# A change to a kernel

A Trainium2 kernel in Tile for eight cores. Each change is traced through the code before it is run; then its result is given, and at the end why.

## The reference

~~~python
import jax, jax.numpy as jnp
from jax import lax
import numpy as np
D_MODEL = 1024
BATCH = 1
SEQ = 512
DEPTH = 1
CHUNK = 64
Q_BLOCK = 128
GLA_HEADS = 4
GLA_DK = 64
GLA_DV = 128
GLA_LOWRANK = 16
GLA_TAU = 16.0
FOX_HEADS = 8
FOX_HD = 64
D_FF = 2816
CONV_W = 3
EPS = 1e-6
GLA_WIDTH = GLA_HEADS * GLA_DV
FOX_WIDTH = FOX_HEADS * FOX_HD
IN_SPLITS = (GLA_HEADS * GLA_DK, GLA_HEADS * GLA_DK, GLA_WIDTH, GLA_WIDTH, GLA_LOWRANK,
             FOX_WIDTH, FOX_WIDTH, FOX_WIDTH, FOX_HEADS, D_MODEL, D_MODEL)
IN_COLS = sum(IN_SPLITS)
IN_OFFSETS = tuple(int(v) for v in np.cumsum(IN_SPLITS)[:-1])
kernel_name = 'hybrid_gla_fox_convffn_block'
def rmsnorm(x, g):
    xf = x.astype(jnp.float32)
    y = xf * lax.rsqrt(jnp.mean(xf * xf, axis=-1, keepdims=True) + EPS)
    return (y * g.astype(jnp.float32)).astype(x.dtype)
def gla_chunked(q, k, v, log_a):
    B, S, H, dk = q.shape
    dv = v.shape[-1]
    n = S // CHUNK
    def blocks(t):
        return t.astype(jnp.float32).reshape(B, n, CHUNK, H, t.shape[-1]).transpose(0, 3, 1, 2, 4)
    qc, kc, vc, la = blocks(q), blocks(k), blocks(v), blocks(log_a)
    b = jnp.cumsum(la, axis=3)
    q_e = qc * jnp.exp(b)
    k_e = kc * jnp.exp(-b)
    causal = jnp.tril(jnp.ones((CHUNK, CHUNK), dtype=bool))
    scores = jnp.where(causal, jnp.einsum('bhnld,bhnmd->bhnlm', q_e, k_e), 0.0)
    o_intra = jnp.einsum('bhnlm,bhnmv->bhnlv', scores, vc)
    b_last = b[:, :, :, -1:, :]
    chunk_kv = jnp.einsum('bhnld,bhnlv->bhndv', kc * jnp.exp(b_last - b), vc)
    decay = jnp.exp(b_last[:, :, :, 0, :])
    def step(state, inp):
        dec, kv = inp
        return dec[..., None] * state + kv, state
    _, prev = lax.scan(step, jnp.zeros((B, H, dk, dv), jnp.float32),
                       (jnp.moveaxis(decay, 2, 0), jnp.moveaxis(chunk_kv, 2, 0)))
    prev = jnp.moveaxis(prev, 0, 2)
    o = o_intra + jnp.einsum('bhnld,bhndv->bhnlv', q_e, prev)
    return o.transpose(0, 2, 3, 1, 4).reshape(B, S, H, dv).astype(v.dtype)
def fox_attention(q, k, v, log_f):
    B, S, H, d = q.shape
    scale = d ** -0.5
    qh, kh, vh = (t.transpose(0, 2, 1, 3) for t in (q, k, v))
    c = jnp.cumsum(log_f.astype(jnp.float32), axis=1).transpose(0, 2, 1)
    outs = []
    for i in range(S // Q_BLOCK):
        lo, hi = i * Q_BLOCK, (i + 1) * Q_BLOCK
        logits = jnp.einsum('bhqd,bhkd->bhqk', qh[:, :, lo:hi], kh[:, :, :hi]).astype(jnp.float32) * scale
        logits = logits + c[:, :, lo:hi, None] - c[:, :, None, :hi]
        mask = jnp.arange(hi)[None, :] <= jnp.arange(lo, hi)[:, None]
        p = jax.nn.softmax(jnp.where(mask, logits, -jnp.inf), axis=-1)
        outs.append(jnp.einsum('bhqk,bhkd->bhqd', p.astype(v.dtype), vh[:, :, :hi]))
    return jnp.concatenate(outs, axis=2).transpose(0, 2, 1, 3)
def causal_dwconv(u, w, bias):
    S = u.shape[1]
    up = jnp.pad(u, ((0, 0), (CONV_W - 1, 0), (0, 0)))
    out = bias
    for j in range(CONV_W):
        out = out + w[j] * up[:, j:j + S]
    return out
def hybrid_layer(x, norm_mix_g, w_in, gla_alpha_w2, gla_alpha_b, gla_out_norm_g,
                 fox_forget_b, fox_q_norm_g, fox_k_norm_g, gate_b, w_gla_branch,
                 w_fox_branch, w_out, norm_ffn_g, w_up, conv_w, conv_b, w_down):
    B, S, _ = x.shape
    h = rmsnorm(x, norm_mix_g)
    gq, gk, gv, gr, glr, fq, fk, fv, ff, g_gla, g_fox = jnp.split(h @ w_in, IN_OFFSETS, axis=-1)
    log_a = jax.nn.log_sigmoid(glr @ gla_alpha_w2 + gla_alpha_b) / GLA_TAU
    o_gla = gla_chunked(gq.reshape(B, S, GLA_HEADS, GLA_DK) * (GLA_DK ** -0.5),
                        gk.reshape(B, S, GLA_HEADS, GLA_DK),
                        gv.reshape(B, S, GLA_HEADS, GLA_DV),
                        log_a.reshape(B, S, GLA_HEADS, GLA_DK))
    o_gla = rmsnorm(o_gla, gla_out_norm_g.reshape(GLA_HEADS, GLA_DV)).reshape(B, S, GLA_WIDTH) * jax.nn.silu(gr)
    fqh = rmsnorm(fq.reshape(B, S, FOX_HEADS, FOX_HD), fox_q_norm_g)
    fkh = rmsnorm(fk.reshape(B, S, FOX_HEADS, FOX_HD), fox_k_norm_g)
    log_f = jax.nn.log_sigmoid(ff + fox_forget_b)
    o_fox = fox_attention(fqh, fkh, fv.reshape(B, S, FOX_HEADS, FOX_HD), log_f).reshape(B, S, FOX_WIDTH)
    y = jax.nn.sigmoid(g_gla + gate_b[0]) * (o_gla @ w_gla_branch) \
        + jax.nn.sigmoid(g_fox + gate_b[1]) * (o_fox @ w_fox_branch)
    x = x + y @ w_out
    a, val = jnp.split(rmsnorm(x, norm_ffn_g) @ w_up, 2, axis=-1)
    a = causal_dwconv(a, conv_w, conv_b)
    return x + (jax.nn.gelu(a) * val) @ w_down
def setup_float32(seed: int = 0) -> dict:
    key = jax.random.key(0)
    ks = jax.random.split(key, 20)
    L = DEPTH
    nrm = jax.random.normal
    return {
        'x': nrm(ks[0], (BATCH, SEQ, D_MODEL), jnp.float32),
        'norm_mix_g': 1.0 + 0.02 * nrm(ks[1], (L, D_MODEL), jnp.float32),
        'w_in': nrm(ks[2], (L, D_MODEL, IN_COLS), jnp.float32) * D_MODEL ** -0.5,
        'gla_alpha_w2': nrm(ks[3], (L, GLA_LOWRANK, GLA_HEADS * GLA_DK), jnp.float32) * GLA_LOWRANK ** -0.5,
        'gla_alpha_b': 0.1 * nrm(ks[4], (L, GLA_HEADS * GLA_DK), jnp.float32),
        'gla_out_norm_g': 1.0 + 0.02 * nrm(ks[5], (L, GLA_WIDTH), jnp.float32),
        'fox_forget_b': 3.0 + nrm(ks[6], (L, FOX_HEADS), jnp.float32),
        'fox_q_norm_g': 1.0 + 0.02 * nrm(ks[7], (L, FOX_HD), jnp.float32),
        'fox_k_norm_g': 1.0 + 0.02 * nrm(ks[8], (L, FOX_HD), jnp.float32),
        'gate_b': 0.1 * nrm(ks[9], (L, 2, D_MODEL), jnp.float32),
        'w_gla_branch': nrm(ks[10], (L, GLA_WIDTH, D_MODEL), jnp.float32) * GLA_WIDTH ** -0.5,
        'w_fox_branch': nrm(ks[11], (L, FOX_WIDTH, D_MODEL), jnp.float32) * FOX_WIDTH ** -0.5,
        'w_out': nrm(ks[12], (L, D_MODEL, D_MODEL), jnp.float32) * D_MODEL ** -0.5,
        'norm_ffn_g': 1.0 + 0.02 * nrm(ks[13], (L, D_MODEL), jnp.float32),
        'w_up': nrm(ks[14], (L, D_MODEL, 2 * D_FF), jnp.float32) * D_MODEL ** -0.5,
        'conv_w': nrm(ks[15], (L, CONV_W, D_FF), jnp.float32) * CONV_W ** -0.5,
        'conv_b': 0.02 * nrm(ks[16], (L, D_FF), jnp.float32),
        'w_down': nrm(ks[17], (L, D_FF, D_MODEL), jnp.float32) * D_FF ** -0.5,
        'norm_final_g': 1.0 + 0.02 * nrm(ks[18], (D_MODEL,), jnp.float32),
    }
def reference_float32(x, norm_mix_g, w_in, gla_alpha_w2, gla_alpha_b, gla_out_norm_g,
              fox_forget_b, fox_q_norm_g, fox_k_norm_g, gate_b, w_gla_branch,
              w_fox_branch, w_out, norm_ffn_g, w_up, conv_w, conv_b, w_down, norm_final_g):
    for l in range(DEPTH):
        x = hybrid_layer(x, norm_mix_g[l], w_in[l], gla_alpha_w2[l], gla_alpha_b[l], gla_out_norm_g[l],
                         fox_forget_b[l], fox_q_norm_g[l], fox_k_norm_g[l], gate_b[l], w_gla_branch[l],
                         w_fox_branch[l], w_out[l], norm_ffn_g[l], w_up[l], conv_w[l], conv_b[l], w_down[l])
    return rmsnorm(x, norm_final_g)
_drawn_inputs = setup_float32
def setup_float32(seed=0):
    import zlib
    import numpy as np
    out = dict(_drawn_inputs(seed))
    spreads = {}
    factors = {'norm_mix_g': 3.38,
     'gla_alpha_b': 3.805,
     'gla_out_norm_g': 8.0,
     'fox_q_norm_g': 8.0,
     'fox_k_norm_g': 8.0,
     'gate_b': 3.737,
     'norm_ffn_g': 11.284,
     'conv_b': 16.702,
     'norm_final_g': 8.444}
    for name, (base, spread) in spreads.items():
        noise = np.random.default_rng([zlib.crc32(name.encode()), seed]).standard_normal(out[name].shape)
        drawn = base * np.exp(spread * noise) if base else spread * noise
        out[name] = __import__('jax').numpy.asarray(drawn.astype(out[name].dtype))
    for name, factor in factors.items():
        out[name] = (out[name] * factor).astype(out[name].dtype)
    return out
def setup_inputs():
    return {k: jnp.asarray(v).astype(jnp.bfloat16) for k, v in setup_float32(0).items()}
def reference(**inputs):
    out = reference_float32(**{k: v.astype(jnp.float32) for k, v in inputs.items()})
    return jax.tree.map(lambda v: v.astype(jnp.bfloat16), out)
~~~

## The kernel

This version passes the check below.

~~~python
import numpy as np
from concourse import bass, mybir
from concourse.libnrt import CoreAddress, get_dma_mask_from_physical, logical_to_physical_core_id
from concourse.masks import make_identity
FP = mybir.dt.float32
BF = mybir.dt.bfloat16
U8 = mybir.dt.uint8
AF = mybir.ActivationFunctionType
ALU = mybir.AluOpType
ENG = mybir.EngineType
GROUPS = [list(range(8))]
ALL8 = ("core_a", "core_b", "hbm")
PAIRS = ("core_a", "core_b")
EPS = 1e-6
FT = (128, 128, 96)
def input_shard_spec():
    return {
        "x": (None, ALL8, None),
        "gla_alpha_w2": (None, None, PAIRS),
        "gla_alpha_b": (None, PAIRS),
        "gla_out_norm_g": (None, PAIRS),
        "fox_forget_b": (None, ALL8),
        "conv_w": (None, None, ALL8),
        "conv_b": (None, ALL8),
    }
def kernel(tc, ins, outs):
    nc = tc.nc
    out = outs[0]
    act = nc.scalar.activation
    vec = nc.vector
    pool = nc.gpsimd
    mm = nc.tensor.matmul
    ld = nc.sync.dma_start
    la = nc.scalar.dma_start
    with (
        tc.sbuf_pool(name="sb", bufs=1) as sb,
        tc.psum_pool(name="ps", bufs=8) as pp,
        tc.manual_schedule(engines={ENG.PE, ENG.SP, ENG.Pool, ENG.DVE, ENG.Activation}),
    ):
        def T(name, shape, dt=BF):
            return sb.tile(shape, dt, name=name)
        def F32(cols=512, parts=128):
            t = sb.tile([128, 512], FP, name="f32", tag="f32", bufs=11)
            return t[:parts, 0:cols]
        def PS(shape=(128, 512), dt=FP):
            return pp.tile(list(shape), dt, name="bank", tag="bank")
        evx = T("evx", [128, 2, 4, 8, 64])
        evgate = [T(f"evgate{i}", [128, 8, 64]) for i in range(2)]
        evg = T("evg", [128, 8, 64])
        evs = T("evs", [64, 8, 128])
        evf = T("evf", [128, 8, 64])
        evh = T("evh", [128, 4, 8, 2, 64])
        evhg = T("evhg", [128, 8, 512])
        evr = T("evr", [128, 8, 64], FP)
        evu = [T(f"evu{i}", [128, 8, 128]) for i in range(3)]
        fin = T("fin", [128, 8, 518], mybir.dt.uint16)
        outst = T("outst", [128, 4, 2, 512])
        wrm = T("wrm", [128, 512])
        vec.memset(wrm[:], 1.0)
        xsl = T("xsl", [64, 1024])
        ld(out=xsl[:], in_=ins["x"][0])
        nc.scalar.preload_act_table_set("abs_reciprocal_sqrt_and_small")
        cg = T("cg", [8, 128])
        la(out=cg[:], in_=ins["norm_mix_g"].rearrange("o (k p) -> (o k) p", p=128))
        wi = ins["w_in"][0].rearrange("(k p) c -> p k c", p=128)
        wff = T("wff", [128, 8, 81])
        la(out=wff[:, :, 65:81], in_=wi[:, :, 1536:1552])
        ident = T("ident", [128, 128])
        make_identity(nc, ident[:])
        w2d = T("w2d", [17, 64])
        pid = nc.sync.partition_id()
        hp = pid // 2
        def wload(dst, off, n):
            return ld(out=dst, in_=wi[:, :, bass.ds(off, n)])
        col = lambda a: a.rearrange("o p -> p o")
        wgv = T("wgv", [128, 8, 128])
        wgqk = T("wgqk", [128, 8, 128])
        wfqk = T("wfqk", [128, 8, 128])
        wgr = T("wgr", [128, 8, 128])
        wgt = T("wgt", [128, 8, 256])
        c1 = T("c1", [128, 3])
        cgate = T("cgate", [128, 2])
        c2 = T("c2", [12, 128])
        c2a = T("c2a", [8, 128])
        pmask = T("pmask", [128, 3], FP)
        par = np.zeros((2, 128, 3), np.float32)
        par[0, 0:64, 0] = 1.0
        par[1, 64:128, 0] = 1.0
        par[0, :, 1] = 1.0
        par[1, :, 2] = 1.0
        ptab = nc.inline_tensor(par, name="parity")
        wload(wfqk[:, :, 0:64], pid * 64 + 1552, 64)
        wload(wfqk[:, :, 64:128], pid * 64 + 2064, 64)
        wload(wff[:, :, 1:65], pid * 64 + 2576, 64)
        wload(wff[:, :, 0:1], pid + 3088, 1)
        wfb = T("wfb", [128, 4, 1024])
        wgb = T("wgb", [128, 4, 1024])
        wo = T("wo", [128, 8, 1024])
        vec.memset(c2[:], 0.0)
        wu = T("wu", [128, 8, 2, 352])
        def load_rest(first):
            gated(wload(wgqk[:, :, 0:64], hp * 64, 64), first)
            wload(wgqk[:, :, 64:128], hp * 64 + 256, 64)
            wload(wgv[:], hp * 128 + 512, 128)
            ld(out=pmask[:], in_=ptab[bass.ds(pid % 2, 1), :, :].rearrange("o p f -> (o p) f"))
            wload(wgr[:], hp * 128 + 1024, 128)
            ld(out=cgate[:], in_=ins["gate_b"][0].rearrange("g c -> (g c)")[bass.ds(pid * 256, 256)].rearrange("(i p) -> p i", p=128))
            wload(wgt[:], pid * 256 + 3096, 256)
            ld(out=c2a[:], in_=ins["norm_ffn_g"].rearrange("o (k p) -> (o k) p", p=128))
            ld(out=wfb[:], in_=ins["w_fox_branch"][0].rearrange("(k p) c -> p k c", p=128))
            load_wgb(0)
            load_wgb(1)
            load_wo(0, 1)
        def load_wgb(h):
            return ld(out=wgb[:, 2 * h:2 * h + 2], in_=ins["w_gla_branch"][0].rearrange("(k p) c -> p k c", p=128)[:, 2 * h:2 * h + 2])
        def load_c2():
            for i in range(3):
                ld(out=c2[3 * i:3 + 3 * i, :FT[i]], in_=ins["conv_w"][0, :, i * 128:i * 128 + FT[i]])
                ld(out=c2[9 + i:10 + i, :FT[i]], in_=ins["conv_b"][:, i * 128:i * 128 + FT[i]])
        def load_wo(a, n):
            v = slice(a, a + 2 * n - 1, 2)
            return ld(out=wo[:, v], in_=ins["w_out"][0].rearrange("(k p) c -> p k c", p=128)[:, v])
        def load_wu(j, lo=0, hi=352):
            wuv = ins["w_up"][0].rearrange("(k p) c -> p k c", p=128)
            return ld(out=wu[:, :, j, lo:hi], in_=wuv[:, :, bass.ds(pid * 352 + j * 2816 + lo, hi - lo)])
        wd = T("wd", [128, 3, 8, 512])
        wdv = ins["w_down"][0].rearrange("(r f) c -> f r c", r=8)
        gz = T("gz", [128, 512])
        def load_gz():
            ld(out=gz[:], in_=ins["norm_final_g"].rearrange("(o c) -> o c", o=1)[:, bass.ds((pid % 2) * 512, 512)].to_broadcast([128, 512]))
        def gated(i, first):
            tc.add_manual_dep(i.ins, first.ins.name, mybir.DependencyInfo(mybir.DependencyClass.Sync, mybir.DependencyReason.DATA), reason="dma turn")
        def load_wd(i, first=None, rs=slice(0, 8), lo=0, hi=512):
            op = ld(out=wd[:FT[i], i, rs, lo:hi], in_=wdv[i * 128:i * 128 + FT[i], rs, bass.ds((pid % 2) * 512 + lo, hi - lo)])
            if first is not None:
                gated(op, first)
        pc = T("pc", [128, 4], FP)
        vec.memset(pc[:, 0:1], EPS)
        vec.memset(pc[0:64, 1:2], 1.0)
        vec.memset(pc[64:128, 1:2], -1.0)
        vec.memset(pc[0:64, 2:3], float(np.log(0.125)))
        vec.memset(pc[64:128, 2:3], 0.0)
        epsc = pc[:, 0:1]
        ones = T("ones", [128, 128])
        vec.memset(ones[:], 1.0)
        blk2 = T("blk2", [128, 128])
        vec.memset(blk2[:], 0.0)
        vec.memset(blk2[0:64, 0:64], 1.0)
        vec.memset(blk2[64:128, 64:128], 1.0)
        zer = T("zer", [128, 128])
        vec.memset(zer[:], 0.0)
        scb = T("scb", [128, 2, 128])
        vec.memset(scb[:], 0.0)
        glrT = T("glrT", [17, 256])
        vec.memset(glrT[:], 1.0)
        gmf = T("gmf", [128, 128])
        pool.affine_select(gmf[:], blk2[:], [[1, 128]], ALU.is_ge, 0.0, base=0, channel_multiplier=-1)
        um = T("um", [128, 128])
        pool.affine_select(um[:], ones[:], [[1, 128]], ALU.is_ge, 0.0, base=0, channel_multiplier=-1)
        tri = T("tri", [128, 128])
        pool.affine_select(tri[:], zer[:], [[-1, 128]], ALU.is_ge, 1e30, base=0, channel_multiplier=1)
        ublk = T("ublk", [128, 128], FP)
        vec.tensor_scalar(ublk[:], gmf[:], -1.0 / 16, None, op0=ALU.mult)
        gm = T("gm", [128, 2, 128], U8)
        vec.tensor_copy(gm[:], gmf[:].unsqueeze(1).to_broadcast([128, 2, 128]))
        sendg = T("sendg", [128, 2, 256])
        pool.memset(sendg[:], 0.0)
        cgf = T("cgf", [128, 8], FP)
        c2f = T("c2f", [128, 12], FP)
        g2f = T("g2f", [128, 8], FP)
        s3 = lambda a: a.rearrange("p (s t) -> p s t", t=64)
        kb = lambda c: c.unsqueeze(2).to_broadcast([128, c.shape[1], 64])
        shared = [evx[:], evgate[0][:], evgate[1][:], evg[:], evs[:], evf[:], evh[:], evr[:], fin[:]] + [e[:] for e in evu]
        with (
            tc.collective(replica_groups=GROUPS, shared_outs=shared, sems=23) as cc,
        ):
            def bcast(i, dst, src, **kw):
                inc = cc.remote_dma_broadcast_einops(dst, src, remote_sem=cc.sems[i], **kw)
                cc.wait_inc(cc.sems[i], inc, acquire=[dst])
            def a2a(i, dst, src):
                bcast(i, dst, src, rearrange="R p S f -> S p R f")
            def ag(i, dst, src):
                bcast(i, dst, src, repeat="R p f -> S p R f")
            wbank = PS()
            def warm(n, cols=512, p=None):
                p = PS() if p is None else p
                for _ in range(n):
                    mm(p[:, 0:cols], lhsT=wrm[:, 0:128], rhs=wrm[:, 0:cols], start=True, stop=True)
            warm(4, p=wbank)
            warm(1, 256, p=wbank)
            pcg = PS([128, 8], BF)
            nc.tensor.transpose(pcg[:], cg[:], ident[0:8, 0:8])
            pxs = [PS([128, 4, 64], BF), PS([128, 4, 64], BF)]
            for k in range(8):
                nc.tensor.transpose(pxs[k // 4][:, k % 4, :], xsl[:, k * 128:(k + 1) * 128], ident[0:64, 0:64])
            warm(1, p=wbank)
            st = T("st", [64, 4], FP)
            junk = T("junk", [64, 2, 512])
            act(junk[:, 0], xsl[:, 0:512], AF.Square, accum_out=st[:, 0:1])
            vec.tensor_tensor_reduce(junk[:, 1], xsl[:, 512:1024], xsl[:, 512:1024], 1.0 / 1024, EPS, ALU.mult, ALU.add, accum_out=st[:, 1:2])
            vec.tensor_copy(cgf[:], pcg[:])
            act(st[:, 3:4], st[:, 0:1], AF.Abs_reciprocal_sqrt, bias=st[:, 1:2], scale=1.0 / 1024)
            nc.scalar.preload_act_table_set("natural_log_exp_and_others")
            la(out=w2d[0:16, :], in_=ins["gla_alpha_w2"][0])
            la(out=w2d[16:17, :], in_=ins["gla_alpha_b"][0:1, :])
            la(out=c1[:, 0:1], in_=ins["fox_forget_b"][0:1, :].to_broadcast([128, 1]))
            la(out=c1[0:64, 1:2], in_=col(ins["fox_q_norm_g"]))
            la(out=c1[64:128, 1:2], in_=col(ins["fox_k_norm_g"]))
            la(out=c1[:, 2:3], in_=col(ins["gla_out_norm_g"]))
            xg = T("xg", [128, 8, 64], FP)
            vec.tensor_tensor(xg[:, 0:4], pxs[0][:], kb(cgf[:, 0:4]), op=ALU.mult)
            dgx = T("dgx", [64, 64])
            vec.tensor_scalar(dgx[:], ident[0:64, 0:64], st[:, 3:4], None, op0=ALU.mult)
            vec.tensor_tensor(xg[:, 4:8], pxs[1][:], kb(cgf[:, 4:8]), op=ALU.mult)
            prs = PS([128, 64])
            mm(prs[:], lhsT=ones[0:64], rhs=dgx[:], start=True, stop=True)
            hs = T("hs", [128, 2, 4, 64])
            for q in range(4):
                h, a = q // 2, 2 * (q % 2)
                hs_op = vec.tensor_tensor(hs[:, h, a:a + 2], xg[:, 2 * q:2 * q + 2], prs[:].unsqueeze(1).to_broadcast([128, 2, 64]), op=ALU.mult)
                bcast((0, 1, 18, 15)[q], evx[:, h, a:a + 2], hs[:, h, a:a + 2], repeat="R p k t -> S p k R t")
            load_rest(hs_op)
            pdv = nc.vector.partition_id()
            half_dve = (pdv % 2) * 256
            res_dve = (pdv % 2) * 2048 + (pdv // 2) * 256
            xs = T("xs", [128, 8, 64])
            for h in range(2):
                vec.tensor_copy(xs[:, 4 * h:4 * h + 4], pxs[h][:])
            hk = lambda k: evx[:, k // 4, k % 4].rearrange("p r t -> p (r t)")
            hkt = lambda k, t: hk(k)[:, t * 128:(t + 1) * 128]
            warm(3, p=wbank)
            ppe = nc.tensor.partition_id()
            half_pe = (ppe % 2) * 256
            even_pe = (ppe // 2) * 256
            warm(4, p=wbank)
            hx = lambda k: hk(k)[:, bass.ds(half_pe, 256)]
            hxt = lambda k, t: hk(k)[:, bass.ds(half_pe + t * 128, 128)]
            def part(p, w, c0, ks, half=False, n=128):
                for k in ks:
                    mm(p[:], lhsT=w[:, k, c0:c0 + n], rhs=hx(k) if half else hk(k), start=(k == 0), stop=(k == 7))
            def proj(w, c0=0, half=False):
                p = PS([128, 256 if half else 512])
                part(p, w, c0, range(8), half)
                return p
            c1f = T("c1f", [128, 3], FP)
            vec.tensor_copy(c1f[:], c1[:])
            vec.tensor_scalar(c1f[0:64, 1:2], c1f[0:64, 1:2], -0.125, None, op0=ALU.mult)
            fb, gqk, gout = c1f[:, 0:1], c1f[:, 1:2], c1f[:, 2:3]
            pfqk = PS()
            ptf = PS([128, 4, 81])
            def tmf(ks):
                for k in ks:
                    for t in range(4):
                        mm(ptf[:, t, :], lhsT=hkt(k, t), rhs=wff[:, k, :], start=(k == 0 and t == 0), stop=(k == 7), skip_group_check=True)
            part(pfqk, wfqk, 0, range(0, 2))
            tmf(range(2))
            part(pfqk, wfqk, 0, range(2, 4))
            tmf(range(2, 4))
            part(pfqk, wfqk, 0, range(4, 8))
            fsq = T("fsq", [128, 512])
            act(fsq[:], pfqk[:], AF.Square)
            tmf(range(4, 6))
            pss = PS()
            mm(pss[:], lhsT=blk2[:], rhs=fsq[:], start=True, stop=True)
            tmf(range(6, 8))
            fr = F32()
            act(fr, pss[:], AF.Ln, bias=epsc, scale=1.0 / 64)
            ffc = T("ffc", [128, 4], FP)
            vec.tensor_scalar(ffc[:], ptf[:, :, 0], fb, None, op0=ALU.add)
            glt = T("glt", [128, 4, 16])
            vec.tensor_copy(glt[:], ptf[:, :, 65:81])
            gbf = T("gbf", [128, 2], FP)
            fl = T("fl", [128, 4, 4], FP)
            fh = T("fh", [128, 4])
            flo = T("flo", [128, 4])
            act(fl[:, 0, :], ffc[:], AF.Abs)
            act(fl[:, 1, :], fl[:, 0, :], AF.Exp, scale=-1.0)
            act(fl[:, 2, :], fl[:, 1, :], AF.Ln, bias=1.0)
            act(fr, fr, AF.Exp, scale=-0.5)
            pgqk = PS([128, 256])
            part(pgqk, wgqk, 0, range(2), True)
            pgl = PS([16, 256])
            for t in range(2):
                mm(pgl[:, t * 128:(t + 1) * 128], lhsT=glt[:].rearrange("p t c -> p (t c)")[:, bass.ds((ppe % 2) * 32 + t * 16, 16)], rhs=ident[:], start=True, stop=True)
            vec.tensor_copy(glrT[0:16, :], pgl[:])
            vec.scalar_tensor_tensor(fl[:, 3, :], ffc[:], 0.0, fl[:, 2, :], op0=ALU.min, op1=ALU.subtract)
            vec.tensor_copy(fh[:], fl[:, 3, :])
            vec.tensor_tensor(flo[:], fl[:, 3, :], fh[:], op=ALU.subtract)
            part(pgqk, wgqk, 0, range(2, 6), True)
            pa = PS([128, 128])
            for t in range(2):
                mm(pa[:, t * 64:(t + 1) * 64], lhsT=glrT[:, t * 128:(t + 1) * 128], rhs=w2d[:], start=True, stop=True)
            pcB = PS()
            pof = PS([128, 4])
            hl = (fh, flo)
            for j in range(4):
                for i, f in enumerate(hl):
                    mm(pcB[:, j * 128:(j + 1) * 128], lhsT=f[:, j:j + 1].to_broadcast([128, 128]), rhs=um[:], start=(i == 0), stop=(i == 1))
            n = 0
            for j in range(3):
                for f in hl:
                    mm(pof[:, j + 1:4], lhsT=ones[:], rhs=f[:, j:j + 1].to_broadcast([128, 3 - j]), start=(n == 0), stop=(n == 5), skip_group_check=True)
                    n += 1
            part(pgqk, wgqk, 0, range(6, 8), True)
            qT = T("qT", [64, 512])
            kT = T("kT", [64, 512])
            vec.scalar_tensor_tensor(kT[:], pfqk[64:128, :], gqk[64:128], fr[64:128, :], op0=ALU.mult, op1=ALU.mult)
            ga = F32(128)
            gb = F32(128)
            act(ga, pa[:], AF.Abs)
            vec.tensor_scalar(gb, pa[:], 0.0, None, op0=ALU.min)
            act(ga, ga, AF.Exp, scale=-1.0)
            act(ga, ga, AF.Ln, bias=1.0)
            vec.scalar_tensor_tensor(qT[:], pfqk[0:64, :], gqk[0:64], fr[0:64, :], op0=ALU.mult, op1=ALU.mult)
            nla = T("nla", [128, 2, 2, 64], FP)
            dup = lambda a: a.rearrange("p (t d) -> p t d", d=64).unsqueeze(2).to_broadcast([128, 2, 2, 64])
            pool.tensor_tensor(nla[:], dup(ga), dup(gb), op=ALU.subtract)
            off = T("off", [128, 4], FP)
            act(off[:, 1:4], pof[:, 1:4], AF.Copy)
            cB = F32()
            act(cB[:, 0:128], pcB[:, 0:128], AF.Copy)
            for j in range(1, 4):
                act(cB[:, j * 128:(j + 1) * 128], pcB[:, j * 128:(j + 1) * 128], AF.Identity, bias=off[:, j:j + 1])
            qe = T("qe", [64, 256])
            ke = T("ke", [64, 256])
            gP = T("gP", [64, 4], FP)
            qd = T("qd", [64, 3, 64])
            qP = T("qP", [64, 4, 64])
            q3 = qe[:].rearrange("p (n l) -> p n l", l=64)
            ge = F32(256)
            gd = T("gd", [64, 4], FP)
            ptg = PS([128, 2, 128])
            def gval(ks):
                for k in ks:
                    for t in range(2):
                        mm(ptg[:, t, :], lhsT=hxt(k, t), rhs=wgv[:, k, :], start=(k == 0 and t == 0), stop=(k == 7), skip_group_check=True)
            tmg = T("tmg", [128, 2, 128])
            fv = T("fv", [128, 4, 64])
            vd = T("vd", [128, 4, 2, 64])
            sendgt = [T(f"sendgt{i}", [128, 8, 64]) for i in range(2)]
            def sigmoid(i, p, e, c):
                act(e[:, c], p[:], AF.Exp, scale=-1.0, bias=gbf[:, i:i + 1])
                yield
                act(e[:, c], e[:, c], AF.Ln, bias=1.0)
                yield
                yield act(sendgt[i][:].rearrange("p s t -> p (s t)")[:, c], e[:, c], AF.Exp, scale=-1.0)
            lg = [F32((t + 1) * 128) for t in range(4)]
            pm = [T(f"pm{t}", [128, (t + 1) * 128]) for t in range(4)]
            pT = [T(f"pT{t}", [128, t + 1, 128]) for t in range(4)]
            dg = [T(f"dg{t}", [128, 128]) for t in range(4)]
            fs = [T(f"fs{t}", [128, 4], FP) for t in range(4)]
            sp = [None] * 4
            def qk(t):
                w = (t + 1) * 128
                sp[t] = PS([128, w])
                mm(sp[t][:], lhsT=qT[:, t * 128:w], rhs=kT[:, 0:w], start=True, stop=False, skip_group_check=True)
                mm(sp[t][:, t * 128:w], lhsT=ident[:], rhs=tri[:], start=False, stop=True, skip_group_check=True)
            def logit(t):
                w = (t + 1) * 128
                vec.tensor_tensor_reduce(lg[t], sp[t][:], cB[:, 0:w], 1.0, 3e38, ALU.add, ALU.min, accum_out=fs[t][:, 0:1])
            def expo(t):
                act(pm[t][:], lg[t], AF.Exp, scale=-1.0, bias=fs[t][:, 0:1], accum_out=fs[t][:, 2:3])
            def diag(t, e=vec):
                vec.reciprocal(fs[t][:, 3:4], fs[t][:, 2:3])
                e.tensor_scalar(dg[t][:], ident[:], fs[t][:, 3:4], None, op0=ALU.mult)
            def ptrans(t, cp=None):
                q = PS([128, t + 1, 128])
                for j in range(t + 1):
                    mm(q[:, j, :], lhsT=pm[t][:, j * 128:(j + 1) * 128], rhs=dg[t][:], start=True, stop=True)
                if cp is None:
                    act(pT[t][:], q[:], AF.Copy)
                else:
                    vec.tensor_copy(pT[t][:], q[:])
            def pv(t):
                w = (t + 1) * 128
                for j in range(t + 1):
                    mm(poT[:, t * 128:w], lhsT=vd[:, j].rearrange("p a d -> p (a d)"), rhs=pT[t][:, j, :], start=(j == 0), stop=(j == t), skip_group_check=True)
            gv = lambda t, lo=0, hi=128: tmg[lo:hi, t, :]
            act(fv[:], ptf[:, :, 1:65], AF.Copy)
            pool.tensor_copy(vd[:], fv[:].unsqueeze(2).to_broadcast([128, 4, 2, 64]))
            gval(range(4))
            qk(3)
            logit(3)
            pcu = PS([128, 256])
            for t in range(2):
                mm(pcu[:, t * 128:(t + 1) * 128], lhsT=nla[:, t].rearrange("p e d -> p (e d)"), rhs=ublk[:],
                   start=True, stop=True)
            act(ge, pcu[:], AF.Exp, scale=pc[:, 1:2], bias=pc[:, 2:3])
            act(gd[:], pcu[0:64, :].rearrange("p (n l) -> p n l", l=64)[:, :, 63], AF.Exp)
            expo(3)
            qk(2)
            logit(2)
            gval(range(4, 8))
            act(tmg[:], ptg[:], AF.Copy)
            expo(2)
            qk(1)
            vec.tensor_tensor(ke[:], pgqk[64:128, :], ge[64:128, :], op=ALU.mult)
            pgr = PS([128, 256])
            part(pgr, wgr, 0, range(3), True)
            logit(1)
            expo(1)
            diag(3)
            vec.tensor_tensor(qe[:], pgqk[0:64, :], ge[0:64, :], op=ALU.mult)
            pool.tensor_copy(gP[:, 0:1], pmask[0:64, 2:3])
            for n in range(3):
                pool.tensor_tensor(gP[:, n + 1:n + 2], gP[:, n:n + 1], gd[:, n:n + 1], op=ALU.mult)
            pool.tensor_tensor(qP[:], q3, gP[:].unsqueeze(2).to_broadcast([64, 4, 64]), op=ALU.mult)
            pool.tensor_tensor(qd[:], q3[:, 1:4], gd[:, 0:3].unsqueeze(2).to_broadcast([64, 3, 64]), op=ALU.mult)
            pkd = PS([128, 2, 64], BF)
            for t in range(2):
                nc.tensor.transpose(pkd[:, t, :], ke[:, t * 128:(t + 1) * 128], ident[0:64, 0:64])
            qk(0)
            part(pgr, wgr, 0, range(3, 6), True)
            ket = T("ket", [128, 2, 64])
            vec.tensor_copy(ket[:], pkd[:])
            logit(0)
            diag(2)
            diag(1)
            ptrans(3)
            expo(0)
            part(pgr, wgr, 0, range(6, 8), True)
            pkv = [PS([64, 2, 128]), PS([64, 2, 128])]
            for n in range(4):
                b = (n % 2) * 64
                mm(pkv[n % 2][:, n // 2, :], lhsT=ket[b:b + 64, n // 2, :], rhs=gv(n // 2, b, b + 64), start=True, stop=True)
            psc = PS([128, 2, 128])
            for t in range(2):
                mm(psc[:, t, :], lhsT=ke[:, t * 128:(t + 1) * 128], rhs=qe[:, t * 128:(t + 1) * 128], start=True, stop=True)
            R = F32(512, 64).rearrange("p (n d) -> p n d", n=4)
            Rb = T("Rb", [64, 3, 128])
            sfin = T("sfin", [64, 128])
            def rstep(n):
                vec.scalar_tensor_tensor(R[:, n + 1, :], R[:, n, :], gd[:, n:n + 1], pkv[(n + 1) % 2][:, (n + 1) // 2, :], op0=ALU.mult, op1=ALU.add)
            vec.tensor_copy(R[:, 0, :], pkv[0][:, 0, :])
            rstep(0)
            rstep(1)
            ptrans(2)
            pgt0 = PS()
            part(pgt0, wgt, 0, range(2))
            diag(0)
            rstep(2)
            sfin_op = vec.tensor_scalar(sfin[:], R[:, 3, :], gd[:, 3:4], None, op0=ALU.mult)
            ag(10, evs[:], sfin[:])
            gated(load_wo(2, 1), sfin_op)
            load_wo(4, 2)
            load_wo(1, 1)
            pool.tensor_copy(Rb[:], R[:, 0:3, :])
            ptrans(1)
            poT = PS()
            pv(3)
            part(pgt0, wgt, 0, range(2, 3))
            ptrans(0, vec)
            pv(2)
            pv(1)
            vec.copy_predicated(scb[:], gm[:], psc[:])
            part(pgt0, wgt, 0, range(3, 4))
            pv(0)
            sl = F32(256)
            act(sl, pgr[:], AF.Exp, scale=-1.0)
            act(sl, sl, AF.Ln, bias=1.0)
            act(sl, sl, AF.Exp, scale=-1.0)
            sendf = T("sendf", [128, 512])
            sendf_op = vec.tensor_scalar(sendf[:], poT[:], pmask[:, 0:1], None, op0=ALU.mult)
            a2a(2, evf[:], s3(sendf[:]))
            vec.tensor_scalar(gbf[:], cgate[:], -1.0, None, op0=ALU.mult)
            part(pgt0, wgt, 0, range(4, 8))
            g0 = sigmoid(0, pgt0, F32(), slice(0, 512))
            next(g0)
            pog = PS([128, 256])
            for t in range(2):
                mm(pog[:, t * 128:(t + 1) * 128], lhsT=gv(t), rhs=scb[:, t, :], start=(t == 0), stop=False, skip_group_check=True)
            for n in range(1, 4):
                mm(pog[:, n * 64:(n + 1) * 64], lhsT=Rb[:, n - 1, :], rhs=qd[:, n - 1, :], start=False, stop=False, skip_group_check=True)
            vec.scalar_tensor_tensor(sl, pgr[:], gout, sl, op0=ALU.mult, op1=ALU.mult)
            mm(pog[:], lhsT=evs[:].rearrange("p r d -> p (r d)")[:, bass.ds(even_pe, 128)], rhs=qP[:].rearrange("p n l -> p (n l)"),
               start=False, stop=True, skip_group_check=True)
            gsq = T("gsq", [128, 256])
            act(gsq[:], pog[:], AF.Square)
            vec.tensor_tensor(sl, pog[:], sl, op=ALU.mult)
            pgt1 = [PS([128, 256]), PS([128, 256])]
            def pgate(h, ks):
                for k in ks:
                    mm(pgt1[h][:], lhsT=wgt[:, k, 128:256], rhs=hk(k)[:, h * 256:(h + 1) * 256], start=(k == 0), stop=(k == 7))
            pgate(0, range(4))
            pgs = PS([128, 256])
            mm(pgs[:], lhsT=ones[:], rhs=gsq[:], start=True, stop=True)
            pgate(0, range(4, 8))
            pgate(1, range(8))
            next(g0)
            grs = F32(256)
            act(grs, pgs[:], AF.Ln, bias=epsc, scale=1.0 / 128)
            act(grs, grs, AF.Exp, scale=-0.5)
            sendg_op = vec.tensor_tensor(sendg[:].rearrange("p a t -> p (a t)")[:, bass.ds(half_dve, 256)], sl, grs, op=ALU.mult)
            a2a(4, evg[:], sendg[:].rearrange("p a (s t) -> p (a s) t", t=64))
            gated(load_wo(3, 2), sendg_op)
            next(g0)
            a2a(3, evgate[0][:], sendgt[0][:])
            e1 = F32()
            g1 = [sigmoid(1, pgt1[h], e1, slice(h * 256, (h + 1) * 256)) for h in range(2)]
            for _ in range(3):
                for g in g1:
                    gate_op = next(g)
            a2a(19, evgate[1][:], sendgt[1][:])
            gated(load_wo(7, 1), gate_op)
            load_wu(0, 0, 256)
            load_c2()
            of = T("of", [128, 4, 64])
            vec.tensor_tensor(of[:], evf[:, 0::2, :], evf[:, 1::2, :], op=ALU.add)
            og = T("og", [128, 4, 64])
            og_op = vec.tensor_tensor(og[:], evg[:, 0::2, :], evg[:, 1::2, :], op=ALU.add)
            psf = PS([128, 8, 64])
            for m in range(8):
                for j in range(4):
                    mm(psf[:, m, :], lhsT=wfb[:, j, m * 128:(m + 1) * 128], rhs=of[:, j, :], start=(j == 0), stop=(j == 3))
            y = T("y", [128, 2, 4, 64])
            yf = [T(f"yf{h}", [128, 4, 64])[:] for h in range(2)]
            yg = [T(f"yg{h}", [128, 4, 64])[:] for h in range(2)]
            warm(1)
            psg = [PS([128, 4, 64]), PS([128, 4, 64])]
            for h in range(2):
                for m in range(4):
                    for j in range(4):
                        mm(psg[h][:, m, :], lhsT=wgb[:, j, (2 * m + h) * 128:(2 * m + h + 1) * 128], rhs=og[:, j, :], start=(j == 0), stop=(j == 3))
            psc1 = F32(256).rearrange("p (k t) -> p k t", t=64)
            act(psc1, psf[:, 1::2], AF.Copy)
            pool.tensor_tensor(yf[1], psc1, evgate[1][:, 4:8], op=ALU.mult)
            vec.tensor_tensor(yf[0], psf[:, 0::2], evgate[0][:, 4:8], op=ALU.mult)
            for h in range(2):
                vec.tensor_tensor(yg[h], psg[h][:], evgate[h][:, 0:4], op=ALU.mult)
                vec.tensor_tensor(y[:, h], yf[h], yg[h], op=ALU.add)
            warm(1)
            px = [PS([128, 2, 64]) for _ in range(4)]
            order = [(k, m) for k in range(0, 8, 2) for m in range(8)] + [(k, m) for q in range(4) for k in range(1, 8, 2) for m in (2 * q, 2 * q + 1)]
            for k, m in order:
                mm(px[m // 2][:, m % 2, :], lhsT=wo[:, k, m * 128:(m + 1) * 128], rhs=y[:, k % 2, k // 2, :],
                   start=(k == 0 and m % 2 == 0), stop=(k == 7), skip_group_check=True)
            xq = T("xq", [128, 8, 64])
            xb = T("xb", [128, 8, 64])
            for q in range(4):
                qs = slice(2 * q, 2 * q + 2)
                vec.tensor_tensor(xb[:, qs], px[q][:], xs[:, qs], op=ALU.add)
                ag((5, 9, 11, 14)[q], evh[:, q].rearrange("p r k t -> p r (k t)"), xb[:, qs].rearrange("p k t -> p (k t)"))
            pg2 = PS([128, 8], BF)
            nc.tensor.transpose(pg2[:], c2a[:], ident[0:8, 0:8])
            vec.tensor_copy(g2f[:], pg2[:])
            pxq = PS([128, 64])
            for h in range(2):
                act(xq[:, 4 * h:4 * h + 4], xb[:, 4 * h:4 * h + 4], AF.Square)
                for k in range(4 * h, 4 * h + 4):
                    mm(pxq[:], lhsT=ones[:], rhs=xq[:, k, :], start=(k == 0), stop=(k == 7))
            xr = T("xr", [128, 64], FP)
            act(xr[:], pxq[:], AF.Ln, bias=epsc, scale=1.0 / 1024)
            last_exp = act(xr[:], xr[:], AF.Exp, scale=-0.5)
            ag(12, evr[:], xr[:])
            gated(load_wu(0, 256, 352), last_exp)
            load_wu(1)
            load_wd(0)
            load_wd(1, rs=slice(0, 4))
            load_gz()
            rall = evr[:].rearrange("p r t -> p (r t)")
            nc.scalar.preload_act_table_set("gelu_apprx_tanh_and_others")
            pc2 = PS([128, 12], BF)
            nc.tensor.transpose(pc2[:], c2[:], ident[0:12, 0:12])
            vec.tensor_copy(c2f[:], pc2[:])
            warm(2)
            for k in range(8):
                vec.tensor_scalar(evhg[:, k].rearrange("p (r t) -> p r t", t=64), evh[:, k // 2, :, k % 2, :], g2f[:, k:k + 1], None, op0=ALU.mult)
            pu = {}
            def up(i, j, ks=range(8)):
                F = FT[i]
                if ks[0] == 0:
                    pu[i, j] = PS([F, 512])
                p = pu[i, j]
                for k in ks:
                    mm(p[:], lhsT=wu[:, k, j, i * 128:i * 128 + F], rhs=evhg[:, k], start=(k == 0), stop=(k == 7))
                return p[:]
            cs = [F32(512, F) for F in FT]
            ars = [F32(512, F) for F in FT]
            w = lambda i, j: c2f[:FT[i], 3 * i + j:1 + 3 * i + j]
            def scale(i, a):
                F = FT[i]
                vec.tensor_tensor(ars[i], a, rall[:F], op=ALU.mult)
                act(cs[i], ars[i], AF.Identity, scale=w(i, 2), bias=c2f[:F, 9 + i:10 + i])
            def conv(i):
                c, ar = cs[i], ars[i]
                vec.scalar_tensor_tensor(c[:, 1:], ar[:, 0:511], w(i, 1), c[:, 1:], op0=ALU.mult, op1=ALU.add)
                vec.scalar_tensor_tensor(c[:, 2:], ar[:, 0:510], w(i, 0), c[:, 2:], op0=ALU.mult, op1=ALU.add)
                act(c, c, AF.Gelu_apprx_tanh)
                pool.tensor_tensor(c, c, rall[:FT[i]], op=ALU.mult)
            def emit(i, v):
                F = FT[i]
                u = T(f"u{i}", [F, 4, 2, 128])
                q = lambda a: a.rearrange("p (a t) -> p a t", a=4)
                vec.tensor_tensor(u[:, :, 0, :], q(cs[i]), q(v), op=ALU.mult)
                op = vec.tensor_copy(u[:, :, 1, :], u[:, :, 0, :])
                a2a(6 + i, evu[i][:F], u[:].rearrange("p a b t -> p (a b) t"))
                if i == 0:
                    load_wd(1, op, rs=slice(4, 8))
                elif i == 1:
                    load_wd(2, op, hi=256)
                else:
                    load_wd(2, op, lo=256)
            for ks in (range(2), range(2, 4)):
                for i in range(2):
                    up(i, 0, ks)
            a0 = up(0, 0, range(4, 8))
            a1 = up(1, 0, range(4, 8))
            a2 = up(2, 0)
            scale(0, a0)
            scale(1, a1)
            conv(0)
            v0 = up(0, 1)
            v1 = up(1, 1)
            conv(1)
            scale(2, a2)
            resT = T("resT", [128, 4, 2, 64])
            for q in range(2):
                vec.tensor_copy(resT[:, 2 * q:2 * q + 2].rearrange("p k a t -> p a k t"),
                                evh[:].rearrange("p q r k t -> p (q r k t)")[:, bass.ds(res_dve + q * 1024, 256)].rearrange("p (a k t) -> p a k t", a=2, k=2))
            emit(0, v0)
            conv(2)
            emit(1, v1)
            emit(2, up(2, 1))
            nc.scalar.preload_act_table_set("abs_reciprocal_sqrt_and_small")
            SL = (slice(0, 256), slice(256, 384), slice(384, 512))
            pd = [PS([128, 256]), PS([128, 128]), PS([128, 128])]
            def down(i, c):
                F = FT[i]
                for r in range(8):
                    mm(pd[c][:], lhsT=evu[i][:F, r, :], rhs=wd[:F, i, r, SL[c]], start=(i == 0 and r == 0), stop=(i == 2 and r == 7), skip_group_check=True)
            for i, c in ((0, 0), (0, 1), (0, 2), (1, 0), (2, 0), (1, 1), (2, 1), (1, 2), (2, 2)):
                down(i, c)
                if (i, c) == (0, 2):
                    for k in range(4):
                        c = max(0, k - 1)
                        o = (k % 2) * 128 if c == 0 else 0
                        mm(pd[c][:, o:o + 128], lhsT=resT[:, k].rearrange("p a t -> p (a t)"), rhs=ident[:],
                           start=False, stop=False, skip_group_check=True)
            zj = T("zj", [128, 512])
            zr = T("zr", [128, 8], FP)
            fz = lambda r, c: fin[:, r, c].bitcast(BF)
            def zsq(c):
                act(zj[:, SL[c]], pd[c][:], AF.Square, accum_out=fin[:, 0, 512 + 2 * c:514 + 2 * c].bitcast(FP))
            def zout(c):
                vec.tensor_tensor(fz(0, SL[c]), pd[c][:], gz[:, SL[c]], op=ALU.mult)
            zout(0)
            zsq(0)
            zout(1)
            zsq(1)
            zsq(2)
            zout(2)
            view = out[0].rearrange("(g p) f -> g p f", p=128)
            turns = ((1,), (2, 3), (4, 5, 6, 7))
            phys = lambda arm, r: logical_to_physical_core_id(arm.logical - arm.logical % 8 + r, arm.node_id_4)
            for arm in tc.SwitchCoreId([ENG.Pool, ENG.SP, ENG.Activation, ENG.DVE], n=128):
                rank = arm.logical % 8
                if rank:
                    dst = CoreAddress.from_physical(phys(arm, 0))
                    turn = 0 if rank == 1 else 1 + rank // 4
                    for part_ in (slice(0, 256), slice(256, 384), slice(512, 518), slice(384, 512)):
                        sem = (20, 21, 22)[turn] if part_.start == 384 else (13, 16, 17)[turn]
                        cc.remote_dma(fin[:, rank, part_], fin[:, 0, part_], remote_sem=cc.sems[sem], pid=dst.pnc, routing_id=dst.rid,
                                      dma_engine_mask=get_dma_mask_from_physical(arm.pa.phys, phys(arm, 0)))
                else:
                    def inc(b, parts):
                        return sum(parts * 2 * bin(get_dma_mask_from_physical(phys(arm, r), arm.pa.phys)).count("1") // 2 for r in turns[b])
                    def late(b):
                        cc.wait_inc(cc.sems[(20, 21, 22)[b]], inc(b, 1), acquire=[fin[:, r, 384:512] for r in turns[b]])
                    def take(b):
                        cc.wait_inc(cc.sems[(13, 16, 17)[b]], inc(b, 3), acquire=[fin[:, r, a] for r in turns[b] for a in (slice(0, 384), slice(512, 518))])
                        g, n = ((0, 1), (1, 1), (2, 2))[b]
                        bs = slice(g, g + n)
                        vec.tensor_reduce(zr[:, bs], fin[:, 2 * g:2 * g + 2 * n, 512:518].bitcast(FP).rearrange("p (g r) c -> p g r c", g=n), axis=mybir.AxisListType.XY, op=ALU.add)
                        act(zr[:, 4 + g:4 + g + n], zr[:, bs], AF.Abs_reciprocal_sqrt, bias=epsc, scale=1.0 / 1024)
                    def give(g, h=slice(0, 2)):
                        vec.tensor_scalar(outst[:, g, h], fz(slice(2 * g + h.start, 2 * g + h.stop), slice(0, 512)), zr[:, 4 + g:5 + g], None, op0=ALU.mult)
                        ld(out=view[g][:, h.start * 512:h.stop * 512], in_=outst[:, g, h].rearrange("p h f -> p (h f)"))
                    take(0)
                    take(1)
                    give(0, slice(0, 1))
                    late(0)
                    give(0, slice(1, 2))
                    take(2)
                    late(1)
                    give(1)
                    late(2)
                    give(2)
                    give(3)
~~~

## The check

Each version is built for the chip and then run in the instruction-level simulator with its race detector on. The run must end, and the outputs must be finite and agree with the reference within bounds. A version can fail by a data race, a semaphore race, a deadlock, NaN or inf, wrong values, a read of memory that it has not written, or a refusal by the build. The simulator fills memory that was never written with NaN and refuses most reads of bytes that still belong to an earlier tile. Tile gives a tile its slot at its first write; tiles of one tag take their slots in the order in which the code first writes them, while other ready work may be reordered; a deadlock over slots is found when the kernel is built.

## Change 1, to the kernel above

~~~diff
--- before.py
+++ after.py
@@ -188,8 +188,8 @@
                     mm(p[:, 0:cols], lhsT=wrm[:, 0:128], rhs=wrm[:, 0:cols], start=True, stop=True)
             warm(4, p=wbank)
             warm(1, 256, p=wbank)
-            pcg = PS([128, 8], BF)
-            nc.tensor.transpose(pcg[:], cg[:], ident[0:8, 0:8])
+            pcg = wbank[:, 0:4].bitcast(BF)
+            nc.tensor.transpose(pcg, cg[:], ident[0:8, 0:8])
             pxs = [PS([128, 4, 64], BF), PS([128, 4, 64], BF)]
             for k in range(8):
                 nc.tensor.transpose(pxs[k // 4][:, k % 4, :], xsl[:, k * 128:(k + 1) * 128], ident[0:64, 0:64])
@@ -198,7 +198,7 @@
             junk = T("junk", [64, 2, 512])
             act(junk[:, 0], xsl[:, 0:512], AF.Square, accum_out=st[:, 0:1])
             vec.tensor_tensor_reduce(junk[:, 1], xsl[:, 512:1024], xsl[:, 512:1024], 1.0 / 1024, EPS, ALU.mult, ALU.add, accum_out=st[:, 1:2])
-            vec.tensor_copy(cgf[:], pcg[:])
+            vec.tensor_copy(cgf[:], pcg)
             act(st[:, 3:4], st[:, 0:1], AF.Abs_reciprocal_sqrt, bias=st[:, 1:2], scale=1.0 / 1024)
             nc.scalar.preload_act_table_set("natural_log_exp_and_others")
             la(out=w2d[0:16, :], in_=ins["gla_alpha_w2"][0])
~~~

### Trace

1. The diff, in order.
 - Hunk 1: `pcg` stops being its own `PS([128, 8], BF)` tile of tag "bank". It becomes `wbank[:, 0:4].bitcast(BF)`: four fp32 words, or 8 bf16 elements, per partition at the start of the warm-up bank. The transpose of `cg` writes there.
 - Hunk 2: `vec.tensor_copy(cgf[:], pcg)` reads the same view. No semaphore changes by hand; the tag has one tile fewer.

2. Operand legality. `wbank` is [128, 512] fp32. Columns 0:4 are 16 bytes, which gives [128, 8] bf16 at an aligned start. `cg` is [8, 128], so its transpose is [128, 8] bf16, the input dtype. The Trainium skill (PSUM page) says transposes write the input dtype uncast and that 2-byte elements go in pairs into 4-byte words. Eight unit-step elements make four aligned pairs, so each lands at its own address. VectorE may read PSUM at any dtype. This closes.

3. Pool slots. `wbank` is first written by `warm(4, p=wbank)`, before the transpose. Later tiles of the tag move one place earlier, while distances among them stay the same. The first eight are now `wbank`, two `pxs`, `prs`, `pfqk`, `ptf`, `pss`, `pgqk`; `pgl` follows. The last write to `wbank`, the `warm(4, p=wbank)` after `ppe`, precedes `pgl` on the PE queue and waits only on earlier work. No cycle appears.

4. Who writes words 0 to 3 of `wbank` before the copy reads them? In code order:
 - `warm(4, p=wbank)`: `mm(p[:, 0:512])`, four times;
 - `warm(1, 256, p=wbank)`: columns 0:256;
 - `nc.tensor.transpose(pcg, cg[:], ...)`: columns 0:4, the gains;
 - eight transposes into `pxs`, other banks;
 - `warm(1, p=wbank)`: default `cols=512`, so `p[:, 0:512]` with `start=True`;
 - then, after the Square and the reduce, `vec.tensor_copy(cgf[:], pcg)`.
 The `warm(1, p=wbank)` between the hunks covers columns 0:4 after the transpose and before the read.

5. Could the copy run before that warm matmul? The copy is traced after it and overlaps its bytes, so the read depends on the matmul through the tile's access history. The read is ordered, hence no race and no bank conflict. The later `warm(3, p=wbank)` is likewise ordered behind the read. PE matmuls run in program order, so the gains are always gone.

6. What the copy reads. `wrm` is all 1.0; contraction over 128 gives 128.0 in every fp32 word, 0x43000000. Viewed as bf16, the low half is 0x0000 (0.0) and the high half 0x4300 (128.0). Hence `cgf` columns are 0, 128, 0, 128, 0, 128, 0, 128 in place of gains near 3.38. The memory was written, so no uninitialised read is raised.

7. Do these numbers stay finite? `xg` multiplies by `cgf`, and `hs` by the row statistic. Half of the 1024 channels are zero, half are 128 times a unit-variance value. With `w_in` of variance 1/1024, a projection has spread 128·sqrt(0.5), about 90. `gla_alpha_w2` keeps that spread in `pa`.

8. The decay: `nla` is the softplus part minus the minimum with 0, averaging about 0.4·90 = 36; `ublk` applies -1/16, about -2.25 per token. At l = 63 of a 64-token chunk the cumulative sum is near -144, with a spread of some tens. Rows 64:128 of `ge` take `AF.Exp` with scale -1, so about exp(144), above the fp32 limit near exp(88.7). That gives inf in many columns.

9. Onward: `ke` = k·inf is inf in bf16. The upper half has exp(-144), underflowing to 0, so `qe` is 0 there. `psc` then forms inf·0 = NaN on causal positions that `copy_predicated` keeps through `gm`. `scb` feeds `pog`, then `sendg`, `og`, `psg`, `y` and the output. The gates `sigmoid` and `sl` also pass through exp of numbers beyond 88.

10. Forecast: legality, slots and ordering close; the gains are overwritten on every schedule by `warm(1, p=wbank)`. The values would be wrong in any case, and the oversized gain drives the GLA exponentials past fp32, so inf and NaN should be met first. Plain wrong values would remain only if the overflow were saturated.

Verdict before the run: it produces NaN or inf (chance of passing: 2 in 100).

### Result

The version produced NaN or inf.

~~~text
concourse.bass_interp.WorkerFailure: Worker process crashed during simulation: 1 (exit code 1), 2 (exit code 1), 3 (exit code 1), 4 (exit code 1), 5 (exit code 1), 6 (exit code 1), 7 (exit code 1), 8 (exit code 1)
Worker 1 raised bass_rust.NonfiniteError: dt.float32@bank_433_set:[[256, 128], [1, 256]]_acted has 5715 nonfinite elements, 17.4407958984375%
(The other workers' errors are in this exception's `raised`, and on stderr.)
~~~

## Trying a fix

Step 4 found it: `warm(1, p=wbank)` erases the transposed gains before `cgf` copies them. Worker 1's 5715 of 128×256 elements (17.44%) fit step 8's overflow, likely while `act(ge, pcu[:], ...)` reads its bank. The transpose must follow that warm-up; moving it keeps the shared bank.

~~~diff
--- before.py
+++ after.py
@@ -190,9 +190,9 @@
             warm(1, 256, p=wbank)
             pcg = wbank[:, 0:4].bitcast(BF)
-            nc.tensor.transpose(pcg, cg[:], ident[0:8, 0:8])
             pxs = [PS([128, 4, 64], BF), PS([128, 4, 64], BF)]
             for k in range(8):
                 nc.tensor.transpose(pxs[k // 4][:, k % 4, :], xsl[:, k * 128:(k + 1) * 128], ident[0:64, 0:64])
             warm(1, p=wbank)
+            nc.tensor.transpose(pcg, cg[:], ident[0:8, 0:8])
             st = T("st", [64, 4], FP)
             junk = T("junk", [64, 2, 512])
~~~

The transpose is now the last write to columns 0:4 before `vec.tensor_copy(cgf[:], pcg)`, and `warm(3, p=wbank)` must wait for that read. The tag still has one tile fewer, and its order of first writes is unchanged. The new PE wait on the copy depends only on earlier loads and work, so no cycle appears. The remaining risk is a later fault hidden by the early stop at the nonfinite values. Chance of passing: 94 in 100.

The patched version passed the check.

The run confirms that the gains survive when their transpose follows the warm-up, and that no second fault was hidden; the patched version was not run on a chip. It does not show which activation raised the message. The patch cures the fault and keeps the shared bank, but the gains' transpose waits behind the `pxs` ones. "The transpose must follow that warm-up" is false: the copy could instead precede it.

## Why change 1 failed

The rule comes from the code: the latest write to the bytes before the read wins, and `warm(1, p=wbank)` covers all 512 columns. Before the change, `pcg` had its own bank, which no warm-up touched.

On a chip the harm would be the same (not run): the Trainium skill (PSUM page) states that PSUM writes land in issue order, so the gains are overwritten there too.

The trace in hindsight. The forecast was right. Step 4 decided it, by listing the writers of words 0 to 3. Steps 6 to 8 carried 128.0 through to the overflow of `ge`. Recounted: eight first-written tiles up to `pgqk`, 128·sqrt(0.5) about 90, 36/16 = 2.25, times 64 = 144.

The result settles the doubt in step 10 about saturation: nonfinite elements were reported. The run ended in an activation, likely the first Exp to overflow, so the NaN chain of step 9 through `psc` and `scb` was not reported. The patched version bears out steps 2 and 3: it passed with the same view and one tile fewer.

To carry over. When a small result is moved into a region of a scratch or warm-up bank, list every later write that overlaps the result's bytes, full-width or not, up to the result's last read; dependency tracking orders the overwrite but does not prevent it.
